# Four-layer transformer with mixed token mixers, followed by a second block

A Trainium2 kernel in Tile, and a series of changes to it. Each change is traced through the code, then its result is given.

`Net` keeps 256 tokens as two 128-row tiles; `block1` runs four layers, each a mixer (`swa`, `lru` or `mla`), an output projection with `ln`, cross attention and `ffn`, and `block2` follows. For each projection, weights and activations are split into a rounded `F32R` high part on ScalarE and a remainder on VectorE, and TensorE sums three products in PSUM. Weights arrive by DMA in three "raw" slots and are split into eight "wh" and eight "wl" slots, while PSUM tags take two "acc", one "po", one "tq", two "sc" and two "tr" banks. `Skew` emits the scores of one attention unit ahead of the values of the unit before it. Tracked tile dependences order the engines: a tile takes its slot at its first write, and the slot passes on when all accesses to the tile are done.

## The kernel

This version passes the check below. Parts that the changes do not touch are left out, as marked.

~~~python
import math
from contextlib import ExitStack
import numpy as np
import concourse.bass as bass
import concourse.tile as tile
from concourse import mybir
from concourse.masks import make_identity
from concourse._compat import with_exitstack
F32 = mybir.dt.float32
F32R = mybir.dt.float32r
I32 = mybir.dt.int32
AF = mybir.ActivationFunctionType
ALU = mybir.AluOpType
AX = mybir.AxisListType.X
P = 128
D = 1024
T = 256
NT = 2
KD = D // P
DEPTH = 4
ALPHA = (2.0 * DEPTH) ** 0.25
LN_EPS = 1e-5
RMS_EPS = 1e-6
DFF = 2816
NFT = DFF // P
NEG = -1e30
GELU_A = 0.044715
GELU_S = math.sqrt(2.0 / math.pi)
TWO_PI = 2.0 * math.pi
def _parts(v, n, bits=12):
    out = []
    for _ in range(n):
        e = math.floor(math.log2(abs(v)))
        q = 2.0 ** (e - bits + 1)
        p = math.floor(v / q) * q
        out.append(p)
        v -= p
    return out
PI_PARTS = _parts(TWO_PI, 3)
PI_PARTS[2] = float(np.float32(TWO_PI - PI_PARTS[0] - PI_PARTS[1]))
LAG = 8
SPLIT = (2, 3)
SPLIT2 = (1, 1)
S_BUFS = {"e": 4, "q": 3, "p": 3, "pT": 3, "o": 1}
PS_BUFS = {"acc": 2, "po": 1, "tq": 1, "sc": 2, "tr": 2}
def col(n):
    return slice(n * 512, n * 512 + 512)
def tok(t):
    return slice(t * P, (t + 1) * P)
class Cols:
    def __init__(self, net, src, K, ncol):
        self.net, self.src, self.K, self.ncol = net, src, K, ncol
        self.kpu = 1024 // ncol
        self.kpr = 2 * self.kpu
        self.got = {}
    def get(self, k):
        if k not in self.got:
            net, ncol = self.net, self.ncol
            k0 = k // self.kpr * self.kpr
            n = min(self.kpr, self.K - k0)
            r = net.raw.tile([P, 2048], F32, tag="raw", name=net.nm("raw"))
            src = self.src(k0, n)
            dst = r[:, : n * ncol]
            if len(src.shape) == 3:
                net.nc.sync.dma_start(dst.rearrange("p (a n) -> p a n", a=n), src)
            else:
                dst = dst.rearrange("p (a g n) -> p a g n", a=n, g=src.shape[2])
                for g in range(src.shape[2]):
                    net.nc.sync.dma_start(dst[:, :, g], src[:, :, g])
            for u in range(0, n, self.kpu):
                m = min(self.kpu, n - u)
                h, l = net.wtile()
                net.split(r[:, u * ncol : (u + m) * ncol], h[:, : m * ncol], l[:, : m * ncol])
                for i in range(m):
                    c = slice(i * ncol, (i + 1) * ncol)
                    self.got[k0 + u + i] = (h[:, c], l[:, c])
        return self.got[k]
class Cat:
    def __init__(self, tiles):
        self.tiles = tiles
    def __getitem__(self, ix):
        a, k, b = ix
        return self.tiles[k // 4][a, k % 4, b]
class Skew:
    def __init__(self):
        self.todo = []
    def unit(self, first, second):
        first()
        self.flush()
        self.todo.append(second)
    def then(self, f):
        self.todo.append(f)
    def flush(self):
        for f in self.todo:
            f()
        self.todo = []
class Net:
    def __init__(self, ctx, tc, I, out, stop=None):
        self.ctx, self.tc, self.I, self.out, self.stop = ctx, tc, I, out, stop
        self.nc = tc.nc
        self.cnt = 0
        self.phase = "start"
    def nm(self, s):
        self.cnt += 1
        return f"{self.phase}.{s}_{self.cnt}"
    def pool(self, name, bufs, ctx=None, **kw):
        return (ctx or self.ctx).enter_context(self.tc.tile_pool(name=name, bufs=bufs, **kw))
    def s(self, tag, shape, dt=F32):
        return self.sp.tile([P] + list(shape), dt, tag=tag, name=self.nm(tag), bufs=S_BUFS[tag])
    def tiny(self, tag, shape):
        return self.tp.tile([P] + list(shape), F32, tag=tag, name=self.nm(tag))
    def wtile(self):
        return (self.wp.tile([P, 1024], F32R, tag="wh", name=self.nm("wh")),
                self.wp.tile([P, 1024], F32R, tag="wl", name=self.nm("wl")))
    def ps(self, tag, shape=(512,)):
        return self.pp.tile([P] + list(shape), F32, tag=tag, name=self.nm(tag), bufs=PS_BUFS[tag])
    def accs(self, t):
        return [self.ps("po"), self.ps("tq")] if t else [self.ps("acc"), self.ps("acc")]
    def vec(self, src, tag, pool=None):
        t = (pool or self.gb).tile([P, D], F32, tag=tag, name=self.nm("vec"))
        self.nc.sync.dma_start(t[:, : src.shape[0]], src.partition_broadcast(P))
        return t
    def split(self, src, hi, lo):
        self.nc.scalar.activation(hi, src, AF.Copy)
        self.nc.vector.tensor_sub(lo, src, hi.bitcast(F32))
    def cols(self, W, c0, ncol, K=KD):
        Wr = W.rearrange("(a p) n -> p a n", p=P)
        return Cols(self, lambda k0, n: Wr[:, k0 : k0 + n, c0 : c0 + ncol], K, ncol)
# ... lines 129 to 136 left out
    def mm_T(self, ps, w, cs, rh, rl, start, stop):
        wh, wl = w
        mm = self.nc.tensor.matmul
        mm(ps, wh[:, cs], rh, start=start, stop=False)
        mm(ps, wh[:, cs], rl, start=False, stop=False)
        mm(ps, wl[:, cs], rh, start=False, stop=stop)
    def proj_nat(self, ps, Th, Tl, t, cols, csel=None):
        for k in range(cols.K):
            self.mm_nat(ps, Th, Tl, k, t, cols.get(k), k == 0, k == cols.K - 1, csel)
    def proj_T(self, ps, cols, c0, Th, Tl):
        for k in range(cols.K):
            self.mm_T(ps, cols.get(k), slice(c0, c0 + P), Th[:, k, :], Tl[:, k, :], k == 0, k == cols.K - 1)
    def transp(self, src, n=4, tag="tr"):
        ps = self.ps(tag, (n, P))
        for j in range(n):
            self.nc.tensor.transpose(ps[:, j], src[:, j * P : (j + 1) * P], self.ident)
        return ps
    def T_split(self, src, hi, lo, n=4):
        self.split(self.transp(src, n), hi, lo)
    def rsqrt(self, v, n, eps):
        r = self.tiny("rs0", [1])
        self.nc.vector.tensor_scalar(r, v, 1.0 / n, eps, ALU.mult, ALU.add)
        o = self.tiny("rs1", [1])
        self.nc.gpsimd.tensor_tensor(o, r, self.mhalf, ALU.pow)
        return o
    def to_xT(self, t, n, src):
        sl = (slice(None), slice(4 * n, 4 * n + 4), tok(t))
        self.T_split(src, self.xTh[sl], self.xTl[sl])
    def new_xT(self):
        self.xTh = self.xp.tile([P, KD, T], F32R, tag="xTh", name=self.nm("xTh"))
        self.xTl = self.xp.tile([P, KD, T], F32R, tag="xTl", name=self.nm("xTl"))
    def new_oT(self):
        return (self.op.tile([P, KD, T], F32R, tag="oTh", name=self.nm("oTh")),
                self.op.tile([P, KD, T], F32R, tag="oTl", name=self.nm("oTl")))
    def ln(self, t, ps, g, b, xT=True):
        nc = self.nc
        x = self.x[t]
# ... lines 174 to 180 left out
        for n in range(2):
# ... lines 182 to 184 left out
            if xT:
                self.to_xT(t, n, xn)
    def steps(self, K, lag, split):
        def kn(t):
            m = K - split[t]
            return [(t, k, n) for k in range(m) for n in range(2)] + [(t, k, n) for n in range(2) for k in range(m, K)]
# ... lines 191 to 195 left out
    def out_proj(self, cols, Th, Tl, tail, lag=LAG, split=SPLIT):
        K = cols.K
        acc, left = {}, [2 * K, 2 * K]
        for t, k, n in self.steps(K, min(lag, K), split):
            if t not in acc:
                acc[t] = self.accs(t)
            self.mm_nat(acc[t][n], Th, Tl, k, t, cols.get(k), k == 0, k == K - 1, lambda a: a[:, col(n)])
            left[t] -= 1
            if not left[t]:
                tail(t, acc[t])
    def ln_tail(self, i, j, xT=True):
        g = self.vec(self.I["ln_g"][i, j], "g")
        b = self.vec(self.I["ln_b"][i, j], "b")
        made = []
        def tail(t, ps):
            if not made and xT:
                self.new_xT()
                made.append(1)
            self.ln(t, ps, g, b, xT)
        return tail
    def setup(self):
        nc, I = self.nc, self.I
        self.const = self.pool("const", 1)
        self.raw = self.pool("raw", 3)
        self.wp = self.pool("w", 8)
        self.xp = self.pool("x", 1)
        self.gb = self.pool("gb", 1)
        self.sp = self.pool("s", 1)
        self.tp = self.pool("tiny", 3)
        self.pp = self.pool("ps", 1, space=bass.MemoryType.PSUM)
        self.ident = self.const.tile([P, P], F32, name="ident")
        make_identity(nc, self.ident)
        self.mhalf = self.const.tile([P, 1], F32, name="mhalf")
        nc.vector.memset(self.mhalf, -0.5)
        self.x = []
        for t in range(NT):
            a = self.xp.tile([P, D], F32, tag=f"x{t}", name=f"x{t}")
            nc.sync.dma_start(a, I["x"][0, tok(t), :])
            self.x.append(a)
        self.new_xT()
        for t in range(NT):
            for n in range(2):
                self.to_xT(t, n, self.x[t][:, col(n)])
    def memkv(self, mp):
        nc, I = self.nc, self.I
        mT = [mp.tile([P, KD, T], F32R, name=self.nm("memT")) for _ in range(2)]
        for t in range(NT):
            for n in range(2):
                m = self.s("e", [512])
                nc.sync.dma_start(m, I["mem"][0, tok(t), col(n)])
                sl = (slice(None), slice(4 * n, 4 * n + 4), tok(t))
                self.split(self.transp(m, 4, "tq"), mT[0][sl], mT[1][sl])
        self.memk = self.memp.tile([P, KD, T], F32, name="memk")
        self.memv = self.memp.tile([P, 2, D], F32, name="memv")
        W = I["mem_w_kv"]
        for p in range(4):
            w = self.cols(W, p * 256, 256)
            for j in range(2):
                ps = self.ps("acc", (T,))
                self.proj_T(ps, w, j * P, *mT)
                nc.scalar.activation(self.memk[:, 2 * p + j], ps, AF.Copy)
        for n in range(2):
            w = self.cols(W, D + n * 512, 512)
            for t in range(NT):
                ps = self.ps("acc")
                self.proj_nat(ps, *mT, t, w)
                nc.scalar.activation(self.memv[:, t, col(n)], ps, AF.Copy)
    def cross(self, i):
        nc, I = self.nc, self.I
        oTh, oTl = self.new_oT()
        ws = [self.cols(I["x_w_q"][i], n * 512, 512) for n in range(2)]
        sc = 256.0 ** -0.5
        def query(t, n):
            ps = self.ps("acc")
            self.proj_nat(ps, self.xTh, self.xTl, t, ws[n])
            q = self.s("e", [512])
            nc.scalar.activation(q, ps, AF.Copy)
            pt = self.transp(q, 4, "tq")
            qT = self.s("q", [4, P])
            nc.vector.tensor_copy(qT, pt)
            return qT
        def attn(t, n, qT):
            p = self.s("p", [2, T])
            def scores():
                pss = self.ps("sc", (2, T))
                for h in range(2):
                    for k in range(2):
                        nc.tensor.matmul(pss[:, h], qT[:, 2 * h + k], self.memk[:, 4 * n + 2 * h + k],
                                         start=k == 0, stop=k == 1)
                nm = self.tiny("nm", [2])
                nc.vector.tensor_reduce(nm, pss, AX, ALU.max)
                nc.vector.tensor_scalar_mul(nm, nm, -sc)
                sm = self.tiny("den", [2])
                for h in range(2):
                    nc.scalar.activation(p[:, h], pss[:, h], AF.Exp, bias=nm[:, h : h + 1], scale=sc,
                                         accum_out=sm[:, h : h + 1])
                rs = self.tiny("rd", [2])
                nc.vector.reciprocal(rs, sm)
                for h in range(2):
                    nc.vector.tensor_scalar_mul(p[:, h], p[:, h], rs[:, h : h + 1])
            def values():
                pT = self.s("pT", [2, 2, P])
                pt = self.transp(p.rearrange("p a n -> p (a n)"))
                nc.scalar.activation(pT.rearrange("p a b n -> p (a b) n"), pt, AF.Copy)
                po = self.ps("po", (4, P))
                for h in range(2):
                    for dt in range(2):
                        for m in range(2):
                            c = (2 * n + h) * 256 + dt * P
                            nc.tensor.matmul(po[:, 2 * h + dt], self.memv[:, m, c : c + P], pT[:, h, m],
                                             start=m == 0, stop=m == 1)
                sl = (slice(None), slice(4 * n, 4 * n + 4), tok(t))
                self.split(po, oTh[sl], oTl[sl])
            return scores, values
        sk = Skew()
        todo = [(t, n) for t in range(NT) for n in range(2)]
        qs = [query(*todo[0])]
        for x, tn in enumerate(todo):
            if x + 1 < len(todo):
                qs.append(query(*todo[x + 1]))
            sk.unit(*attn(*tn, qs[x]))
        sk.flush()
        self.phase += "o"
        self.out_proj(self.cols(I["x_w_o"][i], 0, D), oTh, oTl, self.ln_tail(i, 1))
    def ffn_cols(self, i):
        nc, I = self.nc, self.I
        rows = self.s("p", [4, P])
        for k in range(3):
            nc.sync.dma_start(rows[:44, k], I["f_conv_w"][i, k].rearrange("(f p) -> f p", p=P))
        nc.sync.dma_start(rows[:44, 3], I["f_conv_b"][i].rearrange("(f p) -> f p", p=P))
        ps = self.ps("tr", (4, 44))
        for k in range(4):
            nc.tensor.transpose(ps[:, k], rows[:44, k], self.ident[:44, :44])
        c = self.rp.tile([P, 4, 44], F32, tag="cols", name=self.nm("cols"))
        nc.vector.tensor_copy(c, ps)
        return c
    def nat_chunk(self, ws, t, dst, func=AF.Copy):
        out = []
        for w in ws:
            ps = self.ps("acc")
            self.proj_nat(ps, self.xTh, self.xTl, t, w)
            a = dst[:, len(out)]
            self.nc.scalar.activation(a, ps, func)
            out.append(a)
        return out
    def ffn(self, i, cc, pool):
        nc, I = self.nc, self.I
        W = I["f_w_up"][i]
        NPR = NFT // 2
# ... lines 345 to 383 left out
        def down(p, w, hl, t):
            if p == 0:
                acc[t] = self.accs(t)
            for j in range(2):
                k = 2 * p + j
                for n in range(2):
                    self.mm_nat(acc[t][n], *hl, j, t, w.get(j), k == 0, k == NFT - 1, lambda a, n=n: a[:, col(n)])
        def wdown(p):
            return self.cols(I["f_w_down"][i, p * 256 : (p + 1) * 256], 0, D, 2)
        LAST = 3 if i < DEPTH - 1 else 4
        hl = {}
        def flush(p):
            if p < NPR - LAST:
                w = wdown(p)
                for t in range(NT):
                    down(p, w, hl[p], t)
        with self.tc.tile_pool(name=f"nat{i}", bufs=1) as np_:
            ws = [self.cols(W, b * DFF, 512) for b in range(2)]
            nat = [self.nat_chunk(ws, t, np_.tile([P, 2, 512], F32, name=self.nm("nat"))) for t in range(NT)]
# ... lines 403 to 410 left out
            def tail(t, ps):
                lnt(t, ps)
                if t == 0:
                    self.new_xT()
                self.pre_norm(t, g)
# ... lines 416 to 422 left out
        self.down_end(acc, [wdown(p) for p in range(NPR - LAST, NPR)], [hl[p] for p in range(NPR - LAST, NPR)], tail)
    def down_end(self, acc, ws, hl, tail, split=SPLIT2):
        n_k = 2 * len(ws)
        left = [2 * n_k, 2 * n_k]
        for t, k, n in self.steps(n_k, n_k, split):
            self.mm_nat(acc[t][n], *hl[k // 2], k % 2, t, ws[k // 2].get(k % 2), False, k == n_k - 1,
                        lambda a: a[:, col(n)])
            left[t] -= 1
            if not left[t]:
                tail(t, acc[t])
    def rope(self, x, H, t, outs=None):
        nc = self.nc
        a, b = self.s("e", [H, 64]), self.s("e", [H, 64])
        C = self.ropeC[:, t, None, :].to_broadcast([P, H, 64])
        S0 = self.ropeS[:, t, None, 0:32].to_broadcast([P, H, 32])
        S1 = self.ropeS[:, t, None, 32:64].to_broadcast([P, H, 32])
        nc.vector.tensor_mul(a, x, C)
        nc.vector.tensor_mul(b[:, :, 0:32], x[:, :, 32:64], S0)
        nc.vector.tensor_mul(b[:, :, 32:64], x[:, :, 0:32], S1)
        if outs is None:
            nc.vector.tensor_add(a, a, b)
            return a
        for o in outs:
            nc.vector.tensor_add(o, a, b)
    def swa(self, j, mp):
        nc, I = self.nc, self.I
        W = I["a_w_qkv"][j]
        oTh, oTl = self.new_oT()
        sinks = mp.tile([P, 16], F32, tag="sinks", name=self.nm("sinks"))
        nc.sync.dma_start(sinks, I["a_sinks"][j].partition_broadcast(P))
        kT = mp.tile([P, 4, T], F32, tag="kT", name=self.nm("kT"))
        v = mp.tile([P, 2, 256], F32, tag="v", name=self.nm("v"))
        wkv = self.cols(W, 1024, 512)
        wq = [self.cols(W, n * 512, 512) for n in range(2)]
        def kv(t):
            ps = self.ps("acc")
            self.proj_nat(ps, self.xTh, self.xTl, t, wkv)
            nc.scalar.activation(v[:, t], ps[:, 256:512], AF.Copy)
            kd = self.s("q", [4, 2, 64])
            self.rope(ps[:, 0:256].rearrange("p (h d) -> p h d", d=64), 4, t, [kd[:, :, 0], kd[:, :, 1]])
            pt = self.transp(kd.rearrange("p a b d -> p (a b d)"), 4, "tq")
            nc.scalar.activation(kT[:, :, tok(t)], pt, AF.Copy)
        def q(t, c):
            ps = self.ps("acc")
            self.proj_nat(ps, self.xTh, self.xTl, t, wq[c])
            r = self.rope(ps.rearrange("p (h d) -> p h d", d=64), 8, t)
            qT = self.s("q", [4, P])
            nc.scalar.activation(qT, self.transp(r.rearrange("p h d -> p (h d)"), 4, "tq"), AF.Copy)
            return qT
        sk = Skew()
        def attn(t, c, qT):
            nk = (t + 1) * P
            nh = 512 // nk
            nkt = t + 1
            mask = self.mask[:, 256 - nk : 256]
            den = self.tiny("den", [4, 2])
            nm = self.tiny("nm", [4, 2])
            snk = sinks[:, 8 * c : 8 * c + 8].rearrange("p (a b) -> p a b", b=2)
            po = []
            def group(i0, par):
                r0 = 64 * par
                sm = self.s("p", [nh, nk])
                def scores():
                    ps = self.ps("sc", (nh, nk))
                    for x in range(nh):
                        g = (8 * c + 2 * (i0 + x)) // 4
                        nc.tensor.matmul(ps[:, x], qT[r0 : r0 + 64, i0 + x, :], kT[r0 : r0 + 64, g, :nk],
                                         start=True, stop=True)
                    nc.vector.scalar_tensor_tensor(sm, ps, 0.125, mask[:, None, :].to_broadcast([P, nh, nk]),
                                                   ALU.mult, ALU.add)
                    mx = self.tiny("mx", [nh])
                    nc.vector.tensor_reduce(mx, sm, AX, ALU.max)
                    nmx = nm[:, i0 : i0 + nh, par]
                    nc.vector.tensor_tensor(mx, mx, snk[:, i0 : i0 + nh, par], ALU.max)
                    nc.vector.tensor_scalar_mul(nmx, mx, -1.0)
                    for x in range(nh):
                        nc.scalar.activation(sm[:, x], sm[:, x], AF.Exp, bias=nm[:, i0 + x, par : par + 1],
                                             accum_out=den[:, i0 + x, par : par + 1])
                def values():
                    if not po:
                        po.append(self.ps("po", (8, 64)))
                    pT = self.s("pT", [nh, nkt, P])
                    pt = self.transp(sm.rearrange("p a n -> p (a n)"))
                    nc.scalar.activation(pT.rearrange("p a b n -> p (a b) n"), pt, AF.Copy)
                    for x in range(nh):
                        h = 2 * (i0 + x) + par
                        g = (8 * c + h) // 4
                        for kt in range(nkt):
                            nc.tensor.matmul(po[0][:, h], pT[:, x, kt], v[:, kt, g * 64 : g * 64 + 64],
                                             start=kt == 0, stop=kt == nkt - 1)
                return scores, values
            def finish():
                es = self.tiny("es", [4, 2])
                nc.vector.tensor_add(es, nm, snk)
                nc.scalar.activation(es, es, AF.Exp)
                nc.vector.tensor_add(den, den, es)
                rd = self.tiny("rd", [8])
                nc.vector.reciprocal(rd, den.rearrange("p a b -> p (a b)"))
                o = self.s("o", [8, 64])
                nc.vector.tensor_mul(o, po[0], rd[:, :, None].to_broadcast([P, 8, 64]))
                sl = (slice(None), slice(4 * c, 4 * c + 4), tok(t))
                self.T_split(o.rearrange("p h d -> p (h d)"), oTh[sl], oTl[sl])
            for i0 in range(0, 4, nh):
                for par in range(2):
                    sk.unit(*group(i0, par))
            sk.then(finish)
        kv(0)
        if j:
            q00 = q(0, 0)
            kv(1)
        else:
            kv(1)
            q00 = q(0, 0)
        attn(0, 0, q00)
        q01 = q(0, 1)
        attn(0, 1, q01)
        q10 = q(1, 0)
        attn(1, 0, q10)
        q11 = q(1, 1)
        attn(1, 1, q11)
        sk.flush()
        return oTh, oTl
    def lru(self, j, mp):
        nc, I = self.nc, self.I
        rows = self.s("p", [P])
        vecs = [I["b_conv_w"][j, k] for k in range(4)] + [I[n][j] for n in ("b_conv_b", "b_b_rgate", "b_b_igate", "b_lambda")]
        for n, v in enumerate(vecs):
            nc.sync.dma_start(rows[8 * n : 8 * n + 8], v.rearrange("(f p) -> f p", p=P))
        psr = self.ps("tr", (64,))
        nc.tensor.transpose(psr, rows[:64], self.ident[:64, :64])
        cc = mp.tile([P, 8, 8], F32, name=self.nm("cc"))
        nc.vector.tensor_copy(cc.rearrange("p a b -> p (a b)"), psr)
        half = mp.tile([P, 2, 8], F32, name=self.nm("half"))
        nc.vector.tensor_scalar_mul(half, cc[:, 5:7], 0.5)
        lam = cc[:, 7]
        c4, e = mp.tile([P, 8], F32, name=self.nm("c4")), self.tiny("es", [8])
# ... lines 559 to 566 left out
        u = mp.tile([P, 8, T], F32, name=self.nm("u"))
        uh, ul = self.new_oT()
        W = I["b_w_in"][j]
        ws = [self.cols(W, D + n * 512, 512) for n in range(2)]
        nat = [self.nat_chunk(ws, t, mp.tile([P, 2, 512], F32, tag="am"[t], name=self.nm("nat"))) for t in range(NT)]
# ... lines 572 to 584 left out
        def gate_w(name):
            Wg = I[name][j].rearrange("h (a p) n -> p (h a) n", p=P)
            return Cols(self, lambda k0, n: Wg[:, k0 : k0 + n], 8, 256)
        wr, wi = gate_w("b_w_rgate"), gate_w("b_w_igate")
        am = {}
        def gates(hb):
            if hb % 2 == 0:
                am[hb // 2] = [mp.tile([P, 4, T], F32, tag=n, name=self.nm(n)) for n in "am"]
# ... lines 593 to 636 left out
        gates(2)
        g.append(gelu(1))
        gates(3)
        scan(1)
        g += [gelu(2), gelu(3)]
        yh, yl = self.new_oT()
        for p in range(4):
            f = slice(2 * p, 2 * p + 2)
            nc.vector.scalar_tensor_tensor(g[p], g[p], 0.5, u[:, f], ALU.mult, ALU.mult)
            self.split(g[p], yh[:, f], yl[:, f])
        return yh, yl
    def mla(self, j, mp):
        nc, I = self.nc, self.I
        oTh, oTl = self.new_oT()
        gq = self.vec(I["c_q_norm"][j], "g")
        gkv = self.vec(I["c_kv_norm"][j], "b")
        cq = mp.tile([P, 2, 3, T], F32R, name=self.nm("cq"))
        ckv = mp.tile([P, 2, 2, T], F32R, name=self.nm("ckv"))
        v = mp.tile([P, 2, D], F32, name=self.nm("v"))
        krT = mp.tile([P, T], F32, name=self.nm("krT"))
        wd = self.cols(I["c_w_down"][j], 0, 704)
        for t in range(NT):
            pa, pb = self.ps("acc", (384,)), self.ps("acc", (320,))
            self.proj_nat(pa, self.xTh, self.xTl, t, wd, lambda a: a[:, 0:384])
            self.proj_nat(pb, self.xTh, self.xTl, t, wd, lambda a: a[:, 384:704])
            for ps, n, g, dst in ((pa, 384, gq, cq), (pb, 256, gkv, ckv)):
                sq = self.s("e", [n])
                ss = self.tiny("ss", [1])
                nc.scalar.activation(sq, ps[:, :n], AF.Square, accum_out=ss)
                r = self.rsqrt(ss, n, RMS_EPS)
                nc.vector.scalar_tensor_tensor(sq, ps[:, :n], r, g[:, :n], ALU.mult, ALU.mult)
                self.T_split(sq, dst[:, 0, :, tok(t)], dst[:, 1, :, tok(t)], n // P)
            kd = self.s("q", [2, 64])
            self.rope(pb[:, None, 256:320], 1, t, [kd[:, 0:1], kd[:, 1:2]])
            nc.vector.tensor_copy(krT[:, tok(t)], self.transp(kd.rearrange("p a d -> p (a d)"), 1)[:, 0])
        sc = 192.0 ** -0.5
        Wq = I["c_w_uq"][j]
        Wkv = I["c_w_ukv"][j]
        def shared(hf):
            wq = self.cols(Wq, hf * 768, 768, 3)
            wkv = self.cols(Wkv, hf * 1024, 1024, 2)
            qrT = mp.tile([P, 2, 2, P], F32, tag="qrT", name=self.nm("qrT"), bufs=1)
            for t in range(NT):
# ... lines 680 to 682 left out
                r = self.rope(ps, 4, t)
                nc.vector.tensor_copy(qrT[:, t], self.transp(r.rearrange("p h d -> p (h d)"), 2, "tq"))
                ps = self.ps("acc")
                self.proj_nat(ps, ckv[:, 0], ckv[:, 1], t, wkv,
                              lambda a: a.rearrange("p (h d) -> p h d", d=256)[:, :, 128:256])
                nc.scalar.activation(v[:, t, col(hf)], ps, AF.Copy)
            return wq, wkv, qrT
        def head(hl, wq, wkv):
            ps = self.ps("acc", (2, T))
            self.proj_T(ps[:, 0], wq, hl * 192, cq[:, 0], cq[:, 1])
            self.proj_T(ps[:, 1], wkv, hl * 256, ckv[:, 0], ckv[:, 1])
            qk = self.s("q", [2, T])
            nc.scalar.activation(qk, ps, AF.Copy)
            return qk
        def attn(h, qk, qrT):
            hl = h % 4
            r0 = 64 * (hl % 2)
            p = self.s("p", [384])
            def scores():
                pss = self.ps("sc", (384,))
                for t in range(NT):
                    o = pss[:, t * P : t * P + (t + 1) * P]
                    nk = (t + 1) * P
                    nc.tensor.matmul(o, qk[:, 0, tok(t)], qk[:, 1, :nk], start=True, stop=False)
                    nc.tensor.matmul(o, qrT[r0 : r0 + 64, t, hl // 2], krT[r0 : r0 + 64, :nk], start=False, stop=True)
                nc.vector.scalar_tensor_tensor(p, pss, sc, self.mask[:, 128:512], ALU.mult, ALU.add)
                nm, den, rd = (self.tiny(x, [2]) for x in ("nm", "den", "rd"))
                cs = [slice(t * P, t * P + (t + 1) * P) for t in range(NT)]
                for t in range(NT):
                    nc.vector.tensor_reduce(nm[:, t : t + 1], p[:, cs[t]], AX, ALU.max)
                nc.vector.tensor_scalar_mul(nm, nm, -1.0)
                for t in range(NT):
                    nc.scalar.activation(p[:, cs[t]], p[:, cs[t]], AF.Exp, bias=nm[:, t : t + 1],
                                         accum_out=den[:, t : t + 1])
                nc.vector.reciprocal(rd, den)
                for t in range(NT):
                    nc.vector.tensor_scalar_mul(p[:, cs[t]], p[:, cs[t]], rd[:, t : t + 1])
            def values():
                pT = self.s("pT", [3, P])
                nc.scalar.activation(pT, self.transp(p, 3), AF.Copy)
                pT2 = pT.rearrange("p a n -> p (a n)")
                po = self.ps("po", (T,))
                nc.tensor.matmul(po, v[:, 0, h * P : (h + 1) * P], pT2[:, 0:256], start=True, stop=False)
                nc.tensor.matmul(po[:, P:], v[:, 1, h * P : (h + 1) * P], pT2[:, 256:384], start=False, stop=True)
                self.split(po, oTh[:, h], oTl[:, h])
            return scores, values
        sk = Skew()
        ready = []
        for hf in range(2):
            wq, wkv, qrT = shared(hf)
            for hl in range(4):
                ready.append((4 * hf + hl, head(hl, wq, wkv), qrT))
                if len(ready) > 1:
                    sk.unit(*attn(*ready.pop(0)))
        sk.unit(*attn(*ready.pop(0)))
        sk.flush()
        return oTh, oTl
    def block1(self):
        I = self.I
        n = 0
        with ExitStack() as c2:
# ... lines 744 to 747 left out
            self.ropeC = cp.tile([P, 2, 64], F32, name="ropeC")
            self.ropeS = cp.tile([P, 2, 64], F32, name="ropeS")
            self.mask = cp.tile([P, 512], F32, name="mask")
            for t, nme in ((self.ropeC, "rope_c"), (self.ropeS, "rope_s"), (self.mask, "mask")):
                self.nc.sync.dma_start(t, I[nme])
            for i in range(DEPTH):
                kind, j = i % 3, i // 3
                self.phase = f"b{i}" + ("swa", "lru", "mla")[kind]
                with self.tc.tile_pool(name=f"m{i}", bufs=1) as mp:
                    oT = (self.swa, self.lru, self.mla)[kind](j, mp)
                    if i == 0:
                        self.phase = "memkv"
                        self.memkv(mp)
                self.phase = f"b{i}mo"
                W = I[("a_w_o", "b_w_o", "c_w_o")[kind]][j]
                self.out_proj(self.cols(W, 0, D), *oT, self.ln_tail(i, 0))
                n += 1
                if n == self.stop:
                    return True
                self.phase = f"b{i}x"
                cc = self.ffn_cols(i)
                self.cross(i)
                n += 1
                if n == self.stop:
                    return True
                if i == DEPTH - 1:
                    self.phase = "ang"
                    self.cp = self.pool("c2", 1, side="right")
                    self.angles()
                self.phase = f"b{i}f"
                with self.tc.tile_pool(name=f"pre{i}", bufs=1) as pool:
                    self.ffn(i, cc, pool)
                n += 1
                if n == self.stop:
                    return True
    def row_rsqrt(self, parts, n):
        ss = self.tiny("ss", [2])
        for i, a in enumerate(parts):
            junk = self.s("p", [512])
            self.nc.scalar.activation(junk, a, AF.Square, accum_out=ss[:, i : i + 1])
# ... lines 788 to 792 left out
    def pre_norm(self, t, g):
        x = self.x[t]
        r = self.row_rsqrt([x[:, col(0)], x[:, col(1)]], D)
        for n in range(2):
            u = self.s("pT", [512])
            self.nc.vector.scalar_tensor_tensor(u, x[:, col(n)], r, g[:, col(n)], ALU.mult, ALU.mult)
            self.to_xT(t, n, u)
# ... lines 800 to 811 left out
        def tail(t, ps):
            if not made:
                self.new_xT()
                made.append(1)
            self.post_norm(t, ps, gp)
            self.pre_norm(t, gn)
        return tail
    def angles(self):
        nc, I = self.nc, self.I
        NA = T + 16
        pb = self.s("e", [T], I32)
        nc.sync.dma_start(pb, I["positions_2"][0].partition_broadcast(P))
        pc = self.cp.tile([P, 2], I32, name="posc")
        for t in range(NT):
            nc.sync.dma_start(pc[:, t : t + 1], I["positions_2"][0, tok(t)].unsqueeze(1))
        fr = self.cp.tile([P, 9], F32, name="freqs")
# ... lines 828 to 838 left out
        def nearest(o, a, m):
            nc.vector.tensor_scalar(o, a, 1.0 / TWO_PI, m, ALU.mult, ALU.add)
            nc.vector.tensor_scalar_add(o, o, -m)
        def less(k, part, a):
            nc.vector.scalar_tensor_tensor(r, k, -part, a, ALU.mult, ALU.add)
# ... lines 844 to 854 left out
        self.sin = self.cp.tile([P, NA], F32, name="sin")
        self.cos = self.cp.tile([P, NA], F32, name="cos")
        nc.scalar.activation(self.sin, r, AF.Sin)
        nc.scalar.activation(self.cos, ab, AF.Sin, bias=hp, scale=-1.0)
        self.dC = self.cp.tile([P, 2, 2, 8], F32, name="dC")
        self.dS = self.cp.tile([P, 2, 2, 8], F32, name="dS")
# ... lines 861 to 865 left out
    def b2(self, tag, shape):
        return self.bp.tile([P] + list(shape), F32, tag=tag, name=self.nm(tag))
    def o4(self, tag="o"):
        b = {"o": 2, "ya": 1}[tag]
        return (self.op.tile([P, 4, T], F32R, tag=tag + "h", name=self.nm(tag + "h"), bufs=b),
                self.op.tile([P, 4, T], F32R, tag=tag + "l", name=self.nm(tag + "l"), bufs=b))
    def dil_proj(self, sp):
        nc = self.nc
        W = self.I["w_in_2"][0]
        def cols(c0):
            Wr = W[:, c0 : c0 + 1536].rearrange("(a p) (g s n) -> p a g s n", p=P, g=3, s=4)
            return Cols(self, lambda k0, n: Wr[:, k0 : k0 + n, :, sp, :], KD, 384)
        kT, qT, v = self.b2("B", [3, T]), self.b2("C", [3, T]), self.b2("A", [2, 384])
        wk, wq, wv = cols(7680), cols(6144), cols(9216)
        def roped(w, dst, t):
            ps = self.ps("acc", (384,))
            self.proj_nat(ps, self.xTh, self.xTl, t, w)
# ... lines 883 to 900 left out
    def dil_attn(self, sp, qkv, yh, yl, sk):
        nc = self.nc
        qT, kT, v = qkv
        def tile(t):
            nkt = t + 1
            nk = nkt * P
            parts = ((0, 1, 2),) if t == 0 else ((0, 1), (2,))
            den = self.tiny("den", [2, 2])
            po = []
            def slot(h):
                r0 = 64 * h
                sms = []
                def scores():
                    mxs = self.tiny("mx", [2])
                    for i, gs in enumerate(parts):
                        ps = self.ps("sc", (len(gs), nk))
                        for x, g in enumerate(gs):
                            nc.tensor.matmul(ps[:, x], qT[r0 : r0 + 64, g, tok(t)], kT[r0 : r0 + 64, g, :nk],
                                             start=True, stop=True)
                        sm = self.s("p", [len(gs), nk])
                        nc.vector.scalar_tensor_tensor(sm, ps, 0.125, self.dmask[:, gs[0] : gs[-1] + 1, T - nk :],
                                                       ALU.mult, ALU.add)
                        sms.append(sm.rearrange("p g n -> p (g n)"))
                        nc.vector.tensor_reduce(mxs[:, i : i + 1], sms[i], AX, ALU.max)
                    nm = self.tiny("nm", [1])
                    if t:
                        nc.vector.tensor_tensor(mxs[:, 0:1], mxs[:, 0:1], mxs[:, 1:2], ALU.max)
                    nc.vector.tensor_scalar_mul(nm, mxs[:, 0:1], -1.0)
                    for i in range(len(parts)):
                        nc.scalar.activation(sms[i], sms[i], AF.Exp, bias=nm, accum_out=den[:, h, i : i + 1])
                def values():
                    if not po:
                        po.append(self.ps("po", (2, 64)))
                    m = 0
                    for i, gs in enumerate(parts):
                        n = len(gs) * nkt
                        pT = self.s("pT", [n, P])
                        nc.scalar.activation(pT, self.transp(sms[i], n), AF.Copy)
                        for x in range(n):
                            g, kt = gs[x // nkt], x % nkt
                            nc.tensor.matmul(po[0][:, h], pT[:, x], v[:, kt, g * P + r0 : g * P + r0 + 64],
                                             start=m == 0, stop=m == 3 * nkt - 1)
                            m += 1
                return scores, values
            def finish():
                rd = self.tiny("rd", [2])
                if t:
                    nc.vector.tensor_add(den[:, :, 0], den[:, :, 0], den[:, :, 1])
                nc.vector.reciprocal(rd, den[:, :, 0])
                o = self.s("o", [2, 64])
                nc.vector.tensor_mul(o, po[0], rd[:, :, None].to_broadcast([P, 2, 64]))
                pt = self.transp(o.rearrange("p h d -> p (h d)"), 1)
                self.split(pt[:, 0], yh[:, sp, tok(t)], yl[:, sp, tok(t)])
            for h in range(2):
                sk.unit(*slot(h))
            sk.then(finish)
        for t in range(NT):
            tile(t)
    def gate_proj(self, c0, b, tag, ptag):
        nc = self.nc
        sg = [self.b2(tag, [D]) for _ in range(NT)]
        for n in range(2):
            w = self.cols(self.I["w_in_2"][0], c0 + n * 512, 512)
            bb = self.s("o", [512])
            nc.sync.dma_start(bb, b[col(n)].partition_broadcast(P))
            for t in range(NT):
                ps = self.ps(ptag)
                self.proj_nat(ps, self.xTh, self.xTl, t, w)
                o = sg[t][:, col(n)]
                nc.vector.tensor_add(o, ps, bb)
                nc.scalar.activation(o, o, AF.Tanh, scale=0.5)
        return sg
    def ret_proj(self, h):
        nc = self.nc
        W = self.I["w_in_2"][0]
        out = []
        for c0, tag in ((0, "C"), (1024, "D")):
            w = self.cols(W, c0 + h * 256, 256)
            ps = self.ps("sc", (2, T))
            for j in range(2):
                self.proj_T(ps[:, j], w, j * P, self.xTh, self.xTl)
            a, b = self.b2(tag, [2, T]), self.s("e", [2, T])
            C = self.cos[:, None, :T].to_broadcast([P, 2, T])
            S = self.sin[:, :T]
# ... lines 985 to 988 left out
            nc.vector.tensor_add(a[:, 1], a[:, 1], b[:, 1])
            out.append(a)
        w = self.cols(W, 2048 + h * 512, 512)
        v, sg = self.b2("A", [2, 512]), self.b2("B", [2, 512])
# ... lines 993 to 1041 left out
        def ret_out(h, y, w, t):
            if h == 0:
                acc[t] = self.accs(t)
            for k in range(4):
                for n in range(2):
                    self.mm_nat(acc[t][n], *y, k, t, w.get(k), h == 0 and k == 0, h == 3 and k == 3,
                                lambda a, n=n: a[:, col(n)])
# ... lines 1049 to 1102 left out
    def mlp(self):
        nc, I = self.nc, self.I
        W = I["w_up_2"][0]
        acc = {}
        NPR = 16
# ... lines 1108 to 1136 left out
        def wdown(p):
            return self.cols(I["w_down_2"][0, p * 256 : (p + 1) * 256], 0, D, 2)
        LAST = 4
        hl = {}
        def flush(p):
            if p < NPR - LAST:
                w = wdown(p)
                for t in range(NT):
                    down(p, w, hl[p], t)
# ... lines 1146 to 1188 left out
    def block2(self):
        with ExitStack() as c2:
            self.bp = self.pool("b", 2, c2)
            self.op = self.pool("o2", 1, c2)
            self.dmask = self.cp.tile([P, 3, T], F32, name="dmask")
# ... lines 1194 to 1203 left out
    def finish(self):
        for t in range(NT):
            self.nc.sync.dma_start(self.out[0, tok(t), :], self.x[t])
@with_exitstack
def kernel_body(ctx: ExitStack, tc: tile.TileContext, I, out, stop=None):
    net = Net(ctx, tc, I, out, stop)
    net.setup()
    if net.block1():
        net.finish()
    else:
        net.block2()
def _consts():
# ... lines 1216 to 1218 left out
    def nat(a):
        return np.ascontiguousarray(a.reshape(2, P, -1).transpose(1, 0, 2)).astype(np.float32)
# ... lines 1221 to 1234 left out
    return {
        "dil_mask": np.stack(dil, 1).astype(f32),
        "decay": dec.astype(f32),
        "freqs": np.concatenate([rinv[:, None], np.tile(dfr[None, :], (P, 1))], 1).astype(f32),
# ... lines 1239 to 1242 left out
_INS = [
# ... lines 1244 to 1250 left out
def kernel(**inputs):
# ... lines 1252 to 1257 left out
    for name, a in given.items():
        arrays[f"in_{name}_dram"] = a
        args[name] = nc.dram_tensor(f"in_{name}_dram", a.shape, mybir.dt.from_np(a.dtype), kind="ExternalInput").ap()
    out = nc.dram_tensor("out_0_dram", (1, T, D), F32, kind="ExternalOutput").ap()
# ... lines 1262 to 1266 left out
~~~

## The check

Each version is built for the chip and then run in the instruction-level simulator with its race detector on. The run must end, and the outputs must be finite and agree with the reference within bounds. A version can fail by a data race (a PSUM bank conflict among them), a semaphore race, a deadlock, NaN or inf, wrong values, a read of memory that it has not written, or a refusal by the build. The simulator fills memory that was never written with NaN and refuses most reads of bytes that still belong to an earlier tile. Tile gives a tile its slot at its first write; tiles of one tag take their slots in the order in which the code first writes them, while other ready work may be reordered; a deadlock over slots is found when the kernel is built.

## Change 1, to the kernel above

~~~diff
--- before.py
+++ after.py
@@ -39,9 +39,10 @@
 PI_PARTS = _parts(TWO_PI, 3)
 PI_PARTS[2] = float(np.float32(TWO_PI - PI_PARTS[0] - PI_PARTS[1]))
 LAG = 8
+PIECE = 512
 SPLIT = (2, 3)
 SPLIT2 = (1, 1)
-S_BUFS = {"e": 4, "q": 3, "p": 3, "pT": 3, "o": 1}
+S_BUFS = {"e": 4, "q": 3, "p": 3, "pT": 4, "o": 1}
 PS_BUFS = {"acc": 2, "po": 1, "tq": 1, "sc": 2, "tr": 2}
 def col(n):
     return slice(n * 512, n * 512 + 512)
@@ -52,25 +53,35 @@
         self.net, self.src, self.K, self.ncol = net, src, K, ncol
         self.kpu = 1024 // ncol
         self.kpr = 2 * self.kpu
-        self.got = {}
-    def get(self, k):
-        if k not in self.got:
-            net, ncol = self.net, self.ncol
-            k0 = k // self.kpr * self.kpr
+        self.got, self.raws = {}, {}
+    def load(self, k, pieces=1):
+        net, ncol = self.net, self.ncol
+        k0 = k // self.kpr * self.kpr
+        if k0 not in self.raws:
             n = min(self.kpr, self.K - k0)
-            r = net.raw.tile([P, 2048], F32, tag="raw", name=net.nm("raw"))
+            r = self.raws[k0] = net.raw.tile([P, 2048], F32, tag="raw", name=net.nm("raw"))
             src = self.src(k0, n)
             dst = r[:, : n * ncol]
             if len(src.shape) == 3:
-                net.nc.sync.dma_start(dst.rearrange("p (a n) -> p a n", a=n), src)
+                dst, m = dst.rearrange("p (a n) -> p a n", a=n), n // pieces
+                for x in range(0, n, m):
+                    net.nc.sync.dma_start(dst[:, x : x + m], src[:, x : x + m])
             else:
                 dst = dst.rearrange("p (a g n) -> p a g n", a=n, g=src.shape[2])
                 for g in range(src.shape[2]):
                     net.nc.sync.dma_start(dst[:, :, g], src[:, :, g])
+        return self.raws[k0], k0
+    def get(self, k):
+        if k not in self.got:
+            net, ncol = self.net, self.ncol
+            r, k0 = self.load(k)
+            n = min(self.kpr, self.K - k0)
             for u in range(0, n, self.kpu):
                 m = min(self.kpu, n - u)
                 h, l = net.wtile()
-                net.split(r[:, u * ncol : (u + m) * ncol], h[:, : m * ncol], l[:, : m * ncol])
+                for z in range(0, m * ncol, PIECE):
+                    e = min(z + PIECE, m * ncol)
+                    net.split(r[:, u * ncol + z : u * ncol + e], h[:, z:e], l[:, z:e])
                 for i in range(m):
                     c = slice(i * ncol, (i + 1) * ncol)
                     self.got[k0 + u + i] = (h[:, c], l[:, c])
@@ -82,18 +93,21 @@
         a, k, b = ix
         return self.tiles[k // 4][a, k % 4, b]
 class Skew:
-    def __init__(self):
-        self.todo = []
+    def __init__(self, depth=1):
+        self.depth, self.todo = depth, []
     def unit(self, first, second):
         first()
-        self.flush()
-        self.todo.append(second)
+        if len(self.todo) == self.depth:
+            self.pop()
+        self.todo.append([second])
     def then(self, f):
-        self.todo.append(f)
+        self.todo[-1].append(f)
+    def pop(self):
+        for f in self.todo.pop(0):
+            f()
     def flush(self):
-        for f in self.todo:
-            f()
-        self.todo = []
+        while self.todo:
+            self.pop()
 class Net:
     def __init__(self, ctx, tc, I, out, stop=None):
         self.ctx, self.tc, self.I, self.out, self.stop = ctx, tc, I, out, stop
@@ -227,24 +241,28 @@
         make_identity(nc, self.ident)
         self.mhalf = self.const.tile([P, 1], F32, name="mhalf")
         nc.vector.memset(self.mhalf, -0.5)
-        self.x = []
-        for t in range(NT):
-            a = self.xp.tile([P, D], F32, tag=f"x{t}", name=f"x{t}")
-            nc.sync.dma_start(a, I["x"][0, tok(t), :])
-            self.x.append(a)
+        self.x = [self.xp.tile([P, D], F32, tag=f"x{t}", name=f"x{t}") for t in range(NT)]
+        self.first = self.cols(I["a_w_qkv"][0], 1024, 512)
+        for n in range(2):
+            nc.sync.dma_start(self.x[0][:, col(n)], I["x"][0, tok(0), col(n)])
+        self.first.load(0, 2)
+        nc.sync.dma_start(self.x[1], I["x"][0, tok(1), :])
+        self.first.load(4)
         self.new_xT()
-        for t in range(NT):
-            for n in range(2):
-                self.to_xT(t, n, self.x[t][:, col(n)])
+        self.x_xT(0)
+    def x_xT(self, t):
+        for n in range(2):
+            self.to_xT(t, n, self.x[t][:, col(n)])
     def memkv(self, mp):
         nc, I = self.nc, self.I
-        mT = [mp.tile([P, KD, T], F32R, name=self.nm("memT")) for _ in range(2)]
+        mT = [Cat([mp.tile([P, 4, T], F32R, tag=t, name=self.nm("memT")) for t in tags])
+              for tags in (("kT", "mT1"), ("mT2", "mT3"))]
         for t in range(NT):
             for n in range(2):
                 m = self.s("e", [512])
                 nc.sync.dma_start(m, I["mem"][0, tok(t), col(n)])
-                sl = (slice(None), slice(4 * n, 4 * n + 4), tok(t))
-                self.split(self.transp(m, 4, "tq"), mT[0][sl], mT[1][sl])
+                sl = (slice(None), slice(0, 4), tok(t))
+                self.split(self.transp(m, 4, "tq"), mT[0].tiles[n][sl], mT[1].tiles[n][sl])
         self.memk = self.memp.tile([P, KD, T], F32, name="memk")
         self.memv = self.memp.tile([P, 2, D], F32, name="memv")
         W = I["mem_w_kv"]
@@ -452,7 +470,7 @@
         nc.sync.dma_start(sinks, I["a_sinks"][j].partition_broadcast(P))
         kT = mp.tile([P, 4, T], F32, tag="kT", name=self.nm("kT"))
         v = mp.tile([P, 2, 256], F32, tag="v", name=self.nm("v"))
-        wkv = self.cols(W, 1024, 512)
+        wkv = self.cols(W, 1024, 512) if j else self.first
         wq = [self.cols(W, n * 512, 512) for n in range(2)]
         def kv(t):
             ps = self.ps("acc")
@@ -531,6 +549,7 @@
             q00 = q(0, 0)
             kv(1)
         else:
+            self.x_xT(1)
             kv(1)
             q00 = q(0, 0)
         attn(0, 0, q00)
@@ -652,7 +671,6 @@
         gkv = self.vec(I["c_kv_norm"][j], "b")
         cq = mp.tile([P, 2, 3, T], F32R, name=self.nm("cq"))
         ckv = mp.tile([P, 2, 2, T], F32R, name=self.nm("ckv"))
-        v = mp.tile([P, 2, D], F32, name=self.nm("v"))
         krT = mp.tile([P, T], F32, name=self.nm("krT"))
         wd = self.cols(I["c_w_down"][j], 0, 704)
         for t in range(NT):
@@ -669,6 +687,7 @@
             kd = self.s("q", [2, 64])
             self.rope(pb[:, None, 256:320], 1, t, [kd[:, 0:1], kd[:, 1:2]])
             nc.vector.tensor_copy(krT[:, tok(t)], self.transp(kd.rearrange("p a d -> p (a d)"), 1)[:, 0])
+        v = self.xp.tile([P, 2, D], F32, tag="xTh", name=self.nm("v"))
         sc = 192.0 ** -0.5
         Wq = I["c_w_uq"][j]
         Wkv = I["c_w_ukv"][j]
~~~

The change prefetches the first `wkv` raw tiles in `setup`, splits weights in `PIECE`-wide steps, restructures `Skew`, defers `x_xT(1)` into `swa`, and moves the `memT` tiles and the `v` of `mla` onto other tags. Two things are to be checked: whether every read of `xTh` in `mla` precedes the first write of `v` under that tag, and whether the prefetched `raw` tiles get slots without blocking later loads.

Tag "xTh" of `self.xp` has one slot, and `xTh` and `v` both fill it with 8 KiB per partition. In `mla` the reads of `self.xTh` are the `proj_nat` calls for `pa` and `pb` in the loop over `t` below `wd`. The first write of `v` is `nc.scalar.activation(v[:, t, col(hf)], ps, AF.Copy)` in `shared`, called after that loop; its `wq` has K = 3 and its `wkv` K = 2, the chunk counts of `cq` and `ckv`. The old readers come first and wait for nothing of `v`. The next `new_xT` is written in the `out_proj` tail, behind the last `values` that reads `v`.

`raw` has three slots, and `self.first` takes two. `get` in `kv(0)` finds both tiles through `self.raws` and splits them into four of eight "wh" and "wl" slots, which frees them. The loads for `wq[0]` take the third slot, then a freed one.

`self.x_xT(1)` writes the `tok(1)` columns ahead of `kv(1)`. The `memT` tile under "kT" is written after the last scores that read `kT`.

Verdict: it passes the check.

Result: the version passed the check.

## Change 2, on top of change 1

~~~diff
--- before.py
+++ after.py
@@ -1,4 +1,5 @@
 import math
+from itertools import islice
 from contextlib import ExitStack
 import numpy as np
 import concourse.bass as bass
@@ -39,10 +40,12 @@
 PI_PARTS = _parts(TWO_PI, 3)
 PI_PARTS[2] = float(np.float32(TWO_PI - PI_PARTS[0] - PI_PARTS[1]))
 LAG = 8
+SWA_AHEAD = True
+FILL0 = 1
 PIECE = 512
 SPLIT = (2, 3)
 SPLIT2 = (1, 1)
-S_BUFS = {"e": 4, "q": 3, "p": 3, "pT": 4, "o": 1}
+S_BUFS = {"e": 4, "q": 3, "p": 3, "pT": 4}
 PS_BUFS = {"acc": 2, "po": 1, "tq": 1, "sc": 2, "tr": 2}
 def col(n):
     return slice(n * 512, n * 512 + 512)
@@ -93,18 +96,22 @@
         a, k, b = ix
         return self.tiles[k // 4][a, k % 4, b]
 class Skew:
-    def __init__(self, depth=1):
-        self.depth, self.todo = depth, []
+    def __init__(self, fill=()):
+        self.todo, self.fill = [], iter(fill)
     def unit(self, first, second):
         first()
-        if len(self.todo) == self.depth:
-            self.pop()
+        next(self.fill, None)
+        self.flush()
         self.todo.append([second])
     def then(self, f):
         self.todo[-1].append(f)
     def pop(self):
         for f in self.todo.pop(0):
             f()
+    def rest(self):
+        self.flush()
+        for _ in self.fill:
+            pass
     def flush(self):
         while self.todo:
             self.pop()
@@ -256,13 +263,14 @@
     def memkv(self, mp):
         nc, I = self.nc, self.I
         mT = [Cat([mp.tile([P, 4, T], F32R, tag=t, name=self.nm("memT")) for t in tags])
-              for tags in (("kT", "mT1"), ("mT2", "mT3"))]
+              for tags in (("mT0", "mT1"), ("mT2", "mT3"))]
         for t in range(NT):
             for n in range(2):
                 m = self.s("e", [512])
                 nc.sync.dma_start(m, I["mem"][0, tok(t), col(n)])
                 sl = (slice(None), slice(0, 4), tok(t))
                 self.split(self.transp(m, 4, "tq"), mT[0].tiles[n][sl], mT[1].tiles[n][sl])
+            yield
         self.memk = self.memp.tile([P, KD, T], F32, name="memk")
         self.memv = self.memp.tile([P, 2, D], F32, name="memv")
         W = I["mem_w_kv"]
@@ -272,12 +280,14 @@
                 ps = self.ps("acc", (T,))
                 self.proj_T(ps, w, j * P, *mT)
                 nc.scalar.activation(self.memk[:, 2 * p + j], ps, AF.Copy)
+            yield
         for n in range(2):
             w = self.cols(W, D + n * 512, 512)
             for t in range(NT):
                 ps = self.ps("acc")
                 self.proj_nat(ps, *mT, t, w)
                 nc.scalar.activation(self.memv[:, t, col(n)], ps, AF.Copy)
+                yield
     def cross(self, i):
         nc, I = self.nc, self.I
         oTh, oTl = self.new_oT()
@@ -487,7 +497,7 @@
             qT = self.s("q", [4, P])
             nc.scalar.activation(qT, self.transp(r.rearrange("p h d -> p (h d)"), 4, "tq"), AF.Copy)
             return qT
-        sk = Skew()
+        sk, fill = Skew(), iter(() if j else self.memkv(mp))
         def attn(t, c, qT):
             nk = (t + 1) * P
             nh = 512 // nk
@@ -536,7 +546,7 @@
                 nc.vector.tensor_add(den, den, es)
                 rd = self.tiny("rd", [8])
                 nc.vector.reciprocal(rd, den.rearrange("p a b -> p (a b)"))
-                o = self.s("o", [8, 64])
+                o = self.s("q", [8, 64])
                 nc.vector.tensor_mul(o, po[0], rd[:, :, None].to_broadcast([P, 8, 64]))
                 sl = (slice(None), slice(4 * c, 4 * c + 4), tok(t))
                 self.T_split(o.rearrange("p h d -> p (h d)"), oTh[sl], oTl[sl])
@@ -546,20 +556,24 @@
             sk.then(finish)
         kv(0)
         if j:
-            q00 = q(0, 0)
-            kv(1)
+            qT = q(0, 0)
+            order = ((0, 0), (0, 1), (1, 0), (1, 1))
         else:
             self.x_xT(1)
-            kv(1)
-            q00 = q(0, 0)
-        attn(0, 0, q00)
-        q01 = q(0, 1)
-        attn(0, 1, q01)
-        q10 = q(1, 0)
-        attn(1, 0, q10)
-        q11 = q(1, 1)
-        attn(1, 1, q11)
-        sk.flush()
+            order = ((0, 0), (1, 0), (0, 1), (1, 1))
+        kv(1)
+        if not j:
+            qT = q(0, 0)
+        for n, tc in enumerate(order):
+            qn = q(*order[n + 1]) if n < 3 and SWA_AHEAD else None
+            if n == FILL0:
+                sk.fill = islice(fill, 2)
+            if n == 3:
+                sk.fill = fill
+            attn(*tc, qT)
+            if n < 3:
+                qT = qn or q(*order[n + 1])
+        sk.rest()
         return oTh, oTl
     def lru(self, j, mp):
         nc, I = self.nc, self.I
@@ -774,9 +788,6 @@
                 self.phase = f"b{i}" + ("swa", "lru", "mla")[kind]
                 with self.tc.tile_pool(name=f"m{i}", bufs=1) as mp:
                     oT = (self.swa, self.lru, self.mla)[kind](j, mp)
-                    if i == 0:
-                        self.phase = "memkv"
-                        self.memkv(mp)
                 self.phase = f"b{i}mo"
                 W = I[("a_w_o", "b_w_o", "c_w_o")[kind]][j]
                 self.out_proj(self.cols(W, 0, D), *oT, self.ln_tail(i, 0))
@@ -966,7 +977,7 @@
                 if t:
                     nc.vector.tensor_add(den[:, :, 0], den[:, :, 0], den[:, :, 1])
                 nc.vector.reciprocal(rd, den[:, :, 0])
-                o = self.s("o", [2, 64])
+                o = self.s("q", [2, 64])
                 nc.vector.tensor_mul(o, po[0], rd[:, :, None].to_broadcast([P, 2, 64]))
                 pt = self.transp(o.rearrange("p h d -> p (h d)"), 1)
                 self.split(pt[:, 0], yh[:, sp, tok(t)], yl[:, sp, tok(t)])
@@ -980,7 +991,7 @@
         sg = [self.b2(tag, [D]) for _ in range(NT)]
         for n in range(2):
             w = self.cols(self.I["w_in_2"][0], c0 + n * 512, 512)
-            bb = self.s("o", [512])
+            bb = self.s("e", [512])
             nc.sync.dma_start(bb, b[col(n)].partition_broadcast(P))
             for t in range(NT):
                 ps = self.ps(ptag)
~~~

The change makes `memkv` a generator that `Skew` advances between attention units, reorders the first `swa`, prefetches each query, and moves the "o" tiles to "q" and "e". Two things are to be checked: whether three "q" slots serve the prefetched `qT` tiles and the deferred `o`, and whether the "wh" and "wl" slots that `memkv` needs come free without waiting on projections emitted after it.

`finish` takes `o` from "q", which has three slots. In the first layer the "q" writes run: two `kd`, `qT` of (0, 0), (1, 0) and (0, 1), `o` of (0, 0), `qT` of (1, 1), then `o` of (1, 0), (0, 1) and (1, 1). At the first `o`, both score units of (0, 0) are already emitted, so only `qT` of (1, 0), `qT` of (0, 1) and `o` are live. At `o` of (1, 0), all four of its score units stand earlier; the live tiles are `qT` of (0, 1), `qT` of (1, 1) and `o`. No more than three are live at once: one query in use, one prefetched and one `o`. In `dil_attn`, `o` is read by the `transp` behind it, and in `gate_proj` both adds that read `bb` come before the next `bb`.

`islice(fill, 2)` lets `memkv` run its two transpose steps, which take no weights. `sk.fill = fill` comes at `n == 3`, after `q(1, 0)`, the last reader of `wq[0]`, and `q(1, 1)`, the last of `wq[1]`. Each "wh", "wl" and "acc" slot that `memkv` takes therefore waits only on work emitted before it.

`sk.rest()` drains the generator before `cross`, and tag "mT0" keeps `memT` off the live `kT`.

Verdict: it passes the check.

Result: the version passed the check.

## Change 3, on top of change 1

~~~diff
--- before.py
+++ after.py
@@ -470,7 +470,7 @@
         nc.sync.dma_start(sinks, I["a_sinks"][j].partition_broadcast(P))
         kT = mp.tile([P, 4, T], F32, tag="kT", name=self.nm("kT"))
         v = mp.tile([P, 2, 256], F32, tag="v", name=self.nm("v"))
-        wkv = self.cols(W, 1024, 512) if j else self.first
+        wkv = self.cols(W, 1024, 512)
         wq = [self.cols(W, n * 512, 512) for n in range(2)]
         def kv(t):
             ps = self.ps("acc")
~~~

The change makes `swa` build a fresh `Cols` for `wkv` in every layer, where the first layer used `self.first`, whose loads in `setup` remain. Two things are to be checked: whether the `raw` slots taken by the loads of `self.first` are released without any `get` reading them, and whether the fresh `Cols` delivers the same weight columns to `kv(0)` and `kv(1)`.

`self.first.load(0, 2)` and `self.first.load(4)` in `setup` write two of the three "raw" slots with three DMAs. No `get` of `self.first` is called now, so those DMAs are the only accesses to the two tiles. A tile's slot is released when all its accesses are done, and these DMAs wait on no other tile, so both slots come free when the data has landed. The fresh `Cols` has its own empty `raws`: its first load takes the third slot, its second a slot of `self.first`. The Trainium skill, "DMA: Bandwidth & Descriptors", says that only the first DMA's completion semaphore orders two DMAs; waiting for the release is that wait.

`W` is `I["a_w_qkv"][j]` with `j` equal to 0, and `self.cols(W, 1024, 512)` repeats the arguments of `self.first`. Chunks 0 to 3 now come in one DMA instead of two, with the same bytes. `kv(0)` fills `got` with four "wh" and four "wl" tiles and `kv(1)` reads them again. `self.first` never takes a "wh" slot, so `wq[0]` finds the other four.

Verdict: it passes the check.

Result: the version passed the check.

## Change 4, on top of change 2

~~~diff
--- before.py
+++ after.py
@@ -1,5 +1,4 @@
 import math
-from itertools import islice
 from contextlib import ExitStack
 import numpy as np
 import concourse.bass as bass
@@ -40,8 +39,6 @@
 PI_PARTS = _parts(TWO_PI, 3)
 PI_PARTS[2] = float(np.float32(TWO_PI - PI_PARTS[0] - PI_PARTS[1]))
 LAG = 8
-SWA_AHEAD = True
-FILL0 = 1
 PIECE = 512
 SPLIT = (2, 3)
 SPLIT2 = (1, 1)
@@ -497,7 +494,7 @@
             qT = self.s("q", [4, P])
             nc.scalar.activation(qT, self.transp(r.rearrange("p h d -> p (h d)"), 4, "tq"), AF.Copy)
             return qT
-        sk, fill = Skew(), iter(() if j else self.memkv(mp))
+        sk = Skew(() if j else self.memkv(mp))
         def attn(t, c, qT):
             nk = (t + 1) * P
             nh = 512 // nk
@@ -556,23 +553,19 @@
             sk.then(finish)
         kv(0)
         if j:
-            qT = q(0, 0)
-            order = ((0, 0), (0, 1), (1, 0), (1, 1))
+            q00 = q(0, 0)
+            kv(1)
         else:
             self.x_xT(1)
-            order = ((0, 0), (1, 0), (0, 1), (1, 1))
-        kv(1)
-        if not j:
-            qT = q(0, 0)
-        for n, tc in enumerate(order):
-            qn = q(*order[n + 1]) if n < 3 and SWA_AHEAD else None
-            if n == FILL0:
-                sk.fill = islice(fill, 2)
-            if n == 3:
-                sk.fill = fill
-            attn(*tc, qT)
-            if n < 3:
-                qT = qn or q(*order[n + 1])
+            kv(1)
+            q00 = q(0, 0)
+        attn(0, 0, q00)
+        q01 = q(0, 1)
+        attn(0, 1, q01)
+        q10 = q(1, 0)
+        attn(1, 0, q10)
+        q11 = q(1, 1)
+        attn(1, 1, q11)
         sk.rest()
         return oTh, oTl
     def lru(self, j, mp):
~~~

The change restores the fixed query and attention order in `swa`, hands `memkv` to `Skew` as fill from the first unit on, and removes `islice` and the two ordering constants. Two things are to be checked: whether `memkv` can obtain "wh" and "wl" slots while `wq[0]` and `wq[1]` still have queries to serve, and whether each "q" tile is released before a later one needs its slot.

"wh" has eight slots. `q(0, 0)` splits `wq[0]` into four tiles, which `q(1, 0)` still has to read, and `q(0, 1)` splits `wq[1]` into four more, which `q(1, 1)` still has to read. `attn(0, 0, q00)` has two units, so `next(self.fill, None)` runs the two transpose steps of `memkv` there. The first unit of `attn(0, 1, q01)` resumes it at `w = self.cols(W, p * 256, 256)`, whose 2048 columns of data need two "wh" tiles. All eight slots are held.

The first four slots come free only after the matmuls of `q(1, 0)`. These write an "acc" tile, and tiles of that tag are first written in code order. `memkv` stands ahead with four "acc" tiles, two for each of `p` 0 and 1. The first of them is written by `proj_T`, which reads the "wh" tile that has no slot. The circle is closed: "wh" waits for `q(1, 0)`, that waits for `memkv`'s "acc", and that waits for "wh".

The "q" tag holds: scores that read `qT` are emitted before the next query, and each `o` is read at once. The build deadlocks on "wh".

Verdict: it deadlocks.

Result: the version deadlocked.

~~~text
DeadlockException: Deadlock detected!
Tile b0swa.wh_92_495 (needed by I-497, InstActivation from kernel.py::142) is waiting for a slot of tag 'wh' of pool 'w' (bufs=8); all of that tag's slots are held by b0swa.wh_34_260, b0swa.wh_36_266, b0swa.wh_39_286, b0swa.wh_41_292, b0swa.wh_72_410, b0swa.wh_74_416, b0swa.wh_77_436, b0swa.wh_79_442.
Tile b0swa.raw_143_832 (needed by I-833, InstDMACopy from kernel.py::68) is waiting for a slot of tag 'raw' of pool 'raw' (bufs=3); all of that tag's slots are held by b0swa.raw_107_600, b0swa.raw_127_729, b0swa.raw_91_493.
Tile b0xo.vec_337_1846 (needed by I-1847, InstDMACopy from kernel.py::139) is waiting for a slot of tag 'g' of pool 'gb' (bufs=1); all of that tag's slots are held by b0mo.vec_224_1284.
[cut]
~~~

## Change 5, to the kernel above

~~~diff
--- before.py
+++ after.py
@@ -276,6 +276,7 @@
             return qT
         def attn(t, n, qT):
             p = self.s("p", [2, T])
+            st = {}
             def scores():
                 pss = self.ps("sc", (2, T))
                 for h in range(2):
@@ -310,10 +311,10 @@
         sk = Skew()
         todo = [(t, n) for t in range(NT) for n in range(2)]
         qs = [query(*todo[0])]
-        for x, tn in enumerate(todo):
-            if x + 1 < len(todo):
-                qs.append(query(*todo[x + 1]))
-            sk.unit(*attn(*tn, qs[x]))
+        for i, tn in enumerate(todo):
+            if i + 1 < len(todo):
+                qs.append(query(*todo[i + 1]))
+            sk.unit(*attn(*tn, qs[i])); sk.flush()
         sk.flush()
         self.phase += "o"
         self.out_proj(self.cols(I["x_w_o"][i], 0, D), oTh, oTl, self.ln_tail(i, 1))
~~~

The change adds an unused `st` dictionary in `attn` of `cross`, renames the loop variable over `todo` from `x` to `i`, and flushes `sk` after every unit. Two things are to be checked: whether the "p", "pT" and "po" slots suffice when each `values` directly follows its `scores`, and whether the `i` passed to `x_w_o` and `ln_tail` is the layer index given to `cross`.

`sk.unit(...)` followed by `sk.flush()` leaves `todo` empty, so each `values` is emitted right after its `scores`. One `p` of three "p" slots and one `pT` of three are then in use per unit. The single "po" slot is written by the eight matmuls of `values` and read by `self.split(po, oTh[sl], oTl[sl])` before the next unit writes it. These slots suffice, and `st` is read nowhere.

`cross(self, i)` receives the layer index in `i`, and `ws` reads `I["x_w_q"][i]` while it still holds. `for i, tn in enumerate(todo)` then rebinds that name. `todo` has four entries, so `i` is 3 when the loop ends. The last line builds `self.cols(I["x_w_o"][i], 0, D)` and `self.ln_tail(i, 1)` with 3.

`DEPTH` is 4, so index 3 is legal and nothing is refused. Layers 0, 1 and 2 project their cross attention with layer 3's output weights and normalise with `ln_g[3, 1]` and `ln_b[3, 1]`. Only layer 3 uses its own. The wrong residual passes through every later stage, so finite but wrong values reach the output.

Verdict: it gives wrong values.

Result: the version gave wrong values.

~~~text
output 0 (1, 256, 1024): relative error 6.751e-01 (under 2e-2 is asked for); farthest at (0, 40, 427): -214.62957763671875 for -23.943105697631836
~~~

## Change 6, on top of change 2

~~~diff
--- before.py
+++ after.py
@@ -685,6 +685,7 @@
         gkv = self.vec(I["c_kv_norm"][j], "b")
         cq = mp.tile([P, 2, 3, T], F32R, name=self.nm("cq"))
         ckv = mp.tile([P, 2, 2, T], F32R, name=self.nm("ckv"))
+        v = mp.tile([P, 2, D], F32, name=self.nm("v"))
         krT = mp.tile([P, T], F32, name=self.nm("krT"))
         wd = self.cols(I["c_w_down"][j], 0, 704)
         for t in range(NT):
@@ -701,7 +702,6 @@
             kd = self.s("q", [2, 64])
             self.rope(pb[:, None, 256:320], 1, t, [kd[:, 0:1], kd[:, 1:2]])
             nc.vector.tensor_copy(krT[:, tok(t)], self.transp(kd.rearrange("p a d -> p (a d)"), 1)[:, 0])
-        v = self.xp.tile([P, 2, D], F32, tag="xTh", name=self.nm("v"))
         sc = 192.0 ** -0.5
         Wq = I["c_w_uq"][j]
         Wkv = I["c_w_ukv"][j]
~~~

The change allocates the `v` of `mla` from the layer pool `mp` under its own tag, where it took the "xTh" slot of `self.xp` before. Two things are to be checked: whether `mp` has SBUF room for `v` beside `cq`, `ckv`, `krT`, `qrT` and the pools open around it, and whether the "xTh" slot passes correctly from the old `xTh` to the next `new_xT`.

The tiles of `mp` in `mla` measure, per partition, 6 KiB for `cq`, 4 KiB for `ckv`, 1 KiB for `krT` and 2 KiB for the single `qrT` slot. `v`, at [P, 2, 1024] in float32, adds 8 KiB, which makes 21 KiB. The layer loop of `block1` opens one pool around each mixer, `m{i}`. In the first layer of the version it starts from, that pool holds `sinks` with 64 bytes, `kT` with 4 KiB, `v` with 2 KiB and "mT0" to "mT3" with 4 KiB each, 22 KiB and 64 bytes in all. `m0` is closed before `m2` opens, so 21 KiB goes where more than 22 KiB had room. The kernel above, which passes, also keeps this `v` in `mp`, and its `S_BUFS` counts fourteen slots, as here.

"xTh" has one slot. The old `xTh` is read in `mla` by the `wd` projections for `pa` and `pb`, and its slot is then free. The next tile comes from `new_xT` in `ln_tail`; its first write is `to_xT`, behind the `out_proj` matmuls on `oTh` and `oTl`. None of the old readers waits for it.

`shared(hf)` still writes `v[:, t, col(hf)]` for both `t` before `values` of its four heads reads it.

Verdict: it passes the check.

Result: the version passed the check.

## Change 7, on top of change 2

~~~diff
--- before.py
+++ after.py
@@ -40,8 +40,6 @@
 PI_PARTS = _parts(TWO_PI, 3)
 PI_PARTS[2] = float(np.float32(TWO_PI - PI_PARTS[0] - PI_PARTS[1]))
 LAG = 8
-SWA_AHEAD = True
-FILL0 = 1
 PIECE = 512
 SPLIT = (2, 3)
 SPLIT2 = (1, 1)
@@ -497,7 +495,7 @@
             qT = self.s("q", [4, P])
             nc.scalar.activation(qT, self.transp(r.rearrange("p h d -> p (h d)"), 4, "tq"), AF.Copy)
             return qT
-        sk, fill = Skew(), iter(() if j else self.memkv(mp))
+        sk = Skew(() if j else self.memkv(mp))
         def attn(t, c, qT):
             nk = (t + 1) * P
             nh = 512 // nk
@@ -556,23 +554,19 @@
             sk.then(finish)
         kv(0)
         if j:
-            qT = q(0, 0)
-            order = ((0, 0), (0, 1), (1, 0), (1, 1))
+            q00 = q(0, 0)
+            kv(1)
         else:
             self.x_xT(1)
-            order = ((0, 0), (1, 0), (0, 1), (1, 1))
-        kv(1)
-        if not j:
-            qT = q(0, 0)
-        for n, tc in enumerate(order):
-            qn = q(*order[n + 1]) if n < 3 and SWA_AHEAD else None
-            if n == FILL0:
-                sk.fill = islice(fill, 2)
-            if n == 3:
-                sk.fill = fill
-            attn(*tc, qT)
-            if n < 3:
-                qT = qn or q(*order[n + 1])
+            kv(1)
+            q00 = q(0, 0)
+        attn(0, 0, q00)
+        q01 = q(0, 1)
+        attn(0, 1, q01)
+        q10 = q(1, 0)
+        attn(1, 0, q10)
+        q11 = q(1, 1)
+        attn(1, 1, q11)
         sk.rest()
         return oTh, oTl
     def lru(self, j, mp):
~~~

The change restores the fixed query and attention order in `swa`, drops `SWA_AHEAD` and `FILL0`, and gives `memkv` to `Skew` as fill for all units, keeping the `islice` import. Two things are to be checked: whether the "q" slots hold each `qT` and `o` until their last reads, and whether "wh", "wl" and "acc" slots for `memkv` never depend on queries emitted later.

The "q" writes of the first layer run: two `kd`, `qT` of (0, 0), `qT` of (0, 1), `o` of (0, 0), `qT` of (1, 0), `o` of (0, 1), `qT` of (1, 1) and two more `o`. All scores that read a `qT` are emitted before the next query, and each `o` is read by the `T_split` behind it. Three slots hold them.

`memkv` yields twice without weights, and the two units of `attn(0, 0, q00)` use up those steps. Then `q(0, 1)` splits `wq[1]` into four "wh" tiles, beside the four of `wq[0]`: eight of eight slots. The first unit of `attn(0, 1, q01)` resumes `memkv`, which needs two "wh" tiles for `p` equal to 0.

The tiles of `wq[0]` are held for `q(1, 0)` and those of `wq[1]` for `q(1, 1)`, both emitted later. `q(1, 0)` writes an "acc" tile that comes, in code order, after the "acc" tiles of `memkv`. The first of those is written by a matmul on the "wh" tile without a slot. "wh" waits for `q(1, 0)`, `q(1, 0)` for "acc" order, "acc" for "wh": the build deadlocks.

Verdict: it deadlocks.

Result: the version deadlocked.

~~~text
DeadlockException: Deadlock detected!
Tile b0swa.wh_92_495 (needed by I-497, InstActivation from kernel.py::143) is waiting for a slot of tag 'wh' of pool 'w' (bufs=8); all of that tag's slots are held by b0swa.wh_34_260, b0swa.wh_36_266, b0swa.wh_39_286, b0swa.wh_41_292, b0swa.wh_72_410, b0swa.wh_74_416, b0swa.wh_77_436, b0swa.wh_79_442.
Tile b0swa.raw_143_832 (needed by I-833, InstDMACopy from kernel.py::69) is waiting for a slot of tag 'raw' of pool 'raw' (bufs=3); all of that tag's slots are held by b0swa.raw_107_600, b0swa.raw_127_729, b0swa.raw_91_493.
Tile b0xo.vec_337_1846 (needed by I-1847, InstDMACopy from kernel.py::140) is waiting for a slot of tag 'g' of pool 'gb' (bufs=1); all of that tag's slots are held by b0mo.vec_224_1284.
[cut]
~~~
